# A change to a kernel

A Trainium2 kernel in Tile. Each change is traced through the code before it is run; then its result is given, and at the end why.

## The inputs

From the reference program:

~~~python
D_MODEL = 1024
BATCH = 1
SEQ = 1024
DEPTH = 1
N_GROUPS = 4
GROUP_W = D_MODEL // N_GROUPS
MIX_W = N_GROUPS * GROUP_W
HEADS = 4
HEAD_DIM = GROUP_W // HEADS
Q_BLOCK = 128
EPS = 1e-6
NSA_KV_DIM = HEAD_DIM
CMP_LEN = 32
CMP_STRIDE = 16
CMP_HIDDEN = 256
SLC_BLOCK = 64
SLC_TOPK = 16
WINDOW = 512
N_NSA_BRANCH = 3
DIFF_QK_DIM = HEAD_DIM // 2
DIFF_V_DIM = HEAD_DIM
RET_CHUNK = 128
SSM_HEAD_DIM = HEAD_DIM
SSM_HEADS = GROUP_W // SSM_HEAD_DIM
SSM_GROUPS = 2
SSM_STATE = 128
CONV_W = 4
CONV_CH = GROUP_W + 2 * SSM_GROUPS * SSM_STATE
SSM_CHUNK = 128
N_ALIBI_HEADS = 2 * HEADS
IN_W = sum(w for _, w in IN_LAYOUT)
kernel_name = "hymba_nsa_diff_retnet_ssd_trunk"
_first_inputs = setup_inputs
_narrow_inputs = setup_inputs
~~~

The reference program's inputs, by name, type and shape:

~~~text
x: float32 [1, 1024, 1024]
norm_w: float32 [1, 1024]
w_in: float32 [1, 1024, 3984]
w_out: float32 [1, 1024, 1024]
nsa_pe_k: float32 [1, 32, 64]
nsa_pe_v: float32 [1, 32, 64]
nsa_w_ck1: float32 [1, 2048, 256]
nsa_w_ck2: float32 [1, 256, 64]
nsa_w_cv1: float32 [1, 2048, 256]
nsa_w_cv2: float32 [1, 256, 64]
diff_lam_q1: float32 [1, 32]
diff_lam_k1: float32 [1, 32]
diff_lam_q2: float32 [1, 32]
diff_lam_k2: float32 [1, 32]
diff_subln_w: float32 [1, 64]
ret_gn_w: float32 [1, 256]
ssm_conv_w: float32 [1, 4, 768]
ssm_conv_b: float32 [1, 768]
ssm_dt_bias: float32 [1, 4]
ssm_A_log: float32 [1, 4]
ssm_D: float32 [1, 4]
ssm_norm_w: float32 [1, 256]
final_norm_w: float32 [1024]
~~~

## The kernel

This version passes the check below. Parts that the changes do not touch are left out, as marked.

~~~python
import math
from contextlib import ExitStack
import numpy as np
import concourse.bass as bass
import concourse.tile as tile
from concourse import mybir
from concourse._compat import with_exitstack
F32 = mybir.dt.float32
F32R = mybir.dt.float32r
BF16 = mybir.dt.bfloat16
AF = mybir.ActivationFunctionType
ALU = mybir.AluOpType
AX = mybir.AxisListType.X
PSUM = bass.MemoryType.PSUM
S = 1024
D = 1024
P = 128
NT = S // P
# ... lines 19 to 25 left out
OFF = {}
# ... lines 27 to 31 left out
    OFF[_n] = _o
    _o += _w
def shape_constants():
# ... lines 35 to 52 left out
    ret = np.concatenate([dec.reshape(P, -1), xi.reshape(P, -1), zeta, cd], axis=1)
# ... lines 54 to 65 left out
def merge(*streams):
    live = [[g, float(n), 0] for g, n in streams]
    while live:
        s = min(live, key=lambda e: e[2] / e[1])
        try:
            next(s[0])
            s[2] += 1
        except StopIteration:
            live.remove(s)
def run(g):
    for _ in g:
        pass
def chain(*gens):
    for g in gens:
        yield from g
@with_exitstack
def hybrid_trunk_kernel(ctx: ExitStack, tc: tile.TileContext, a, out, dbg=None):
    nc = tc.nc
    V, A, T, G, SP = nc.vector, nc.scalar, nc.tensor, nc.gpsimd, nc.sync
# ... lines 85 to 95 stand in the diff
    def sb(tag, shape, dt=F32):
        uid[0] += 1
        name = f"{tag}{uid[0]}"
        if tag in rings:
            return rings[tag].tile(shape, dt, name=name, padded_shape=[P] + list(shape[1:]))
        assert slots[tag], tag + " has no free slot"
        s = slots[tag].pop(0)
        t = s.tile(shape, dt, name=name)
        held[t.tensor.name] = (tag, s)
        return t
    def free(*tiles):
        for t in tiles:
            tag, s = held.pop(t.tensor.name)
# ... lines 109 to 115 stand in the diff
    def bc(ap, n):
        return ap[:, :, None].to_broadcast([ap.shape[0], ap.shape[1], n])
    tri = const("tri", [P, 3, P])
    SP.dma_start(tri, a["c_tri"].rearrange("p (a b) -> p a b", a=3))
    ident, tri_le, tri_gt = tri[:, 0, :], tri[:, 1, :], tri[:, 2, :]
# ... lines 121 to 124 left out
    for n, cnt in NVEC:
        vofs[n] = r
        src = a[n][0]
        if len(src.shape) == 1:
            src = src.rearrange("(r c) -> r c", c=P)
        elif src.shape[1] == 64:
            src = src.rearrange("(r two) c -> r (two c)", two=2)
        else:
            src = src.rearrange("w (r c) -> (w r) c", c=P)
# ... lines 134 to 143 left out
        xx = sb("P", [P, D])
# ... lines 145 to 148 left out
    pv = ps("mm", [P, P])
# ... lines 150 to 156 left out
    def rsqrt_mean(dst, ssq, n):
        V.tensor_scalar(dst, ssq, 1.0 / n, EPS, op0=ALU.mult, op1=ALU.add)
        G.tensor_tensor(dst, dst, mhalf[:, :dst.shape[-1]], op=ALU.pow)
    h_hi = [sb("h", [P, S], F32R) for _ in range(NK)]
    h_lo = [sb("h", [P, S], F32R) for _ in range(NK)]
    for u in range(2):
        for t in range(4 * u, 4 * u + 4):
            if u:
# ... lines 165 to 171 stand in the diff
            rsqrt_mean(ss[:, 1:2], ss[:, 0:1], D)
            V.tensor_scalar(xt[t], xt[t], ss[:, 1:2], None, op0=ALU.mult)
        for k in range(NK):
            pt = ps("PT", [P, 512])
            for q in range(4):
                T.transpose(pt[:, q * P:(q + 1) * P], xt[4 * u + q][:, k * P:(k + 1) * P], ident)
            hs = slice(u * 512, u * 512 + 512)
            A.activation(h_hi[k][:, hs], pt, AF.Copy, scale=vcol("norm_w", k))
# ... lines 180 to 186 stand in the diff
    m_causal, m_lower, m_causal_t = mk[:, 0:P], mk[:, P:2 * P], mk[:, 2 * P:3 * P]
    m_cmp = mk[:, 3 * P:].rearrange("p (i n) -> p i n", n=64)
    ident_bf = const("ident_bf", [P, P], BF16)
    V.tensor_copy(ident_bf, ident)
    ones = const("ones", [P, P])
    G.memset(ones, 1.0)
    cret = const("cret", [P, 512 + 256 + 4 + 2])
    SP.dma_start(cret, a["c_ret"])
# ... lines 195 to 197 left out
    def weights(w, cols):
        c = sum(n for _, n in cols)
        step = 8 if c <= 128 else 4
        parts = []
        for k0 in range(0, NK, step):
            raw = sb("wraw", [P, step, c])
            o = 0
            for off, n in cols:
                SP.dma_start(raw[:, :, o:o + n], w[:, k0:k0 + step, off:off + n])
# ... lines 207 to 213 stand in the diff
    def proj_t(cols, evac):
        w = weights(w_in, cols)
        for u in range(2):
            hs = slice(u * 512, u * 512 + 512)
            p = ps("mm", [P, 512])
            for k in range(NK):
                T.matmul(p, w[k][0], h_hi[k][:, hs], start=(k == 0), stop=False)
                T.matmul(p, w[k][1], h_hi[k][:, hs], start=False, stop=False)
                T.matmul(p, w[k][0], h_lo[k][:, hs], start=False, stop=(k == NK - 1))
                if k == 3:
                    yield
            evac(u, p)
            yield
    def proj_n(cols, evac):
        c = sum(n for _, n in cols)
        w = weights(w_in, cols)
        for t in range(NT):
            hs = slice(t * P, (t + 1) * P)
            p = ps("mm", [P, c])
            for k in range(NK):
                T.matmul(p, h_hi[k][:, hs], w[k][0], start=(k == 0), stop=False)
                T.matmul(p, h_hi[k][:, hs], w[k][1], start=False, stop=False)
                T.matmul(p, h_lo[k][:, hs], w[k][0], start=False, stop=(k == NK - 1))
            evac(t, p)
            yield
    def split(hi, lo, src, scale=1.0):
        A.activation(hi, src, AF.Copy, scale=scale)
        if scale == 1.0:
            V.tensor_tensor(lo, src, hi.bitcast(F32), op=ALU.subtract)
        else:
# ... lines 244 to 255 stand in the diff
    for i, n in enumerate(("diff_lam_q1", "diff_lam_k1", "diff_lam_q2", "diff_lam_k2")):
        SP.dma_start(lamt[:, i, :], a[n].to_broadcast([P, 32]))
    lam = const("lam", [P, 4])
    V.tensor_tensor(lamt[:, 0:3:2, :], lamt[:, 0:3:2, :], lamt[:, 1:4:2, :], op=ALU.mult)
    V.tensor_reduce(lam[:, 0:2], lamt[:, 0:3:2, :], axis=AX, op=ALU.add)
    A.activation(lam[:, 0:2], lam[:, 0:2], AF.Exp)
# ... lines 262 to 291 stand in the diff
            yield c0, e
            c0 = e
    def softmax_rows(s, n, nm, den, pt):
        V.tensor_reduce(nm, s[:, :n], axis=AX, op=ALU.max, negate=True)
        A.activation(pt[:, :n], s[:, :n], AF.Exp, bias=nm, scale=1.0, accum_out=den)
    def transposed_pv(o, blocks, first, last):
        done = 0
        i = 0
        while i < len(blocks):
            grp, cols = [], 0
# ... lines 302 to 306 left out
            pt = ps("PT", [P, 512])
# ... lines 308 to 310 left out
            hi, lo = sb("pth", [P, 512], F32R), sb("ptl", [P, 512], F32R)
            split(hi[:kk, :cols], lo[:kk, :cols], pt[:kk, :cols])
            for (vv, pb), c in grp:
                w = len(pb) * P
                oc = slice(pb[0][0], pb[0][0] + w)
                done += 1
                T.matmul(o[:, oc], vv, hi[:kk, c:c + w], start=(first and done == 1), stop=False)
                T.matmul(o[:, oc], vv, lo[:kk, c:c + w], start=False, stop=(last and done == len(blocks)))
            yield
    r0 = const("r0", [P, NT, 4])
# ... lines 321 to 329 stand in the diff
                n = (i + 1) * P
# ... lines 331 to 337 stand in the diff
                    T.matmul(s[:, i * P:n], ident_bf, m_causal, start=False, stop=True)
                    pp = sb("P", [P, S])
                    softmax_rows(s, n, st[:, m:m + 1], st[:, 2 + m:3 + m], pp)
                    pm.append(pp)
                V.tensor_scalar(st[:, 2:4], st[:, 2:4], 1e-30, None, op0=ALU.max)
                V.reciprocal(st[:, 4:6], st[:, 2:4])
                V.tensor_copy(r0[:, i, h:h + 1], st[:, 4:5])
                V.scalar_tensor_tensor(st[:, 6:7], st[:, 5:6], neglam, st[:, 2:3], op0=ALU.mult, op1=ALU.mult)
                V.scalar_tensor_tensor(pm[0][:, :n], pm[1][:, :n], st[:, 6:7], pm[0][:, :n],
                                       op0=ALU.mult, op1=ALU.add)
                pa.append(pm[0])
                yield
            o = ps("O", [P, 256])
# ... lines 351 to 364 stand in the diff
    def diff_finish():
        for t in range(NT):
            p = ps("PT", [P, 256])
            for j in range(2):
                T.transpose(p[:, j * P:(j + 1) * P], y_diff[j][:, t * P:(t + 1) * P], ident)
            y, sq, st = sb("t", [P, 4, 64]), sb("t", [P, 4, 64]), sb("sm", [P, 8])
            V.tensor_tensor(y, p.rearrange("p (h d) -> p h d", h=4), bc(r0[:, t, :], 64), op=ALU.mult)
            G.tensor_tensor(sq, y, y, op=ALU.mult)
            V.tensor_reduce(st[:, 0:4], sq, axis=AX, op=ALU.add)
            rsqrt_mean(st[:, 4:8], st[:, 0:4], 64)
            V.tensor_tensor(y, y, bc(st[:, 4:8], 64), op=ALU.mult)
            SP.dma_start(d_diff[t * P:(t + 1) * P, :].rearrange("p (h d) -> p h d", h=4), y)
            yield
        free(y_diff[0], y_diff[1])
    dtt = const("dtt", [P, 10, 32])
    ex = const("ex", [P, 3, 32])
    hst = const("hst", [P, 2, P])
    dskip = const("dskip", [P, 4])
    cwh = const("cwh", [P, 30])
    def ssd_prep():
        b = const("ssmb", [P, 8])
        SP.dma_start(b[:, 0:4], a["ssm_dt_bias"].to_broadcast([P, 4]))
        SP.dma_start(b[:, 4:8], a["ssm_A_log"].to_broadcast([P, 4]))
        SP.dma_start(dskip, a["ssm_D"].to_broadcast([P, 4]))
        V.tensor_scalar(cwh, vec[:, vofs["ssm_conv_w"]:vofs["ssm_conv_w"] + 30], 0.5, None, op0=ALU.mult)
        A.activation(b[:, 4:8], b[:, 4:8], AF.Exp)
        V.tensor_scalar(b[:, 4:8], b[:, 4:8], -1.0, None, op0=ALU.mult)
        u, w, e, r, s, s2, acc, dt, da, dd = [dtt[:, i, :] for i in range(10)]
        def hb(ap):
            return ap[:, None, :].to_broadcast([P, NT, 4])
        def v3(ap):
            return ap.rearrange("p (c h) -> p c h", h=4)
        V.tensor_tensor(v3(u), dtraw, hb(b[:, 0:4]), op=ALU.add)
        V.scalar_tensor_tensor(w, u, -1.0, u, op0=ALU.mult, op1=ALU.max)
        A.activation(e, w, AF.Exp, scale=-1.0)
        V.tensor_scalar(w, e, 2.0, None, op0=ALU.add)
        V.reciprocal(r, w)
        V.tensor_tensor(s, e, r, op=ALU.mult)
        V.tensor_tensor(s2, s, s, op=ALU.mult)
        V.tensor_scalar(acc, s2, 1.0 / 17, None, op0=ALU.mult)
        for d in (15, 13, 11, 9, 7, 5, 3):
            V.scalar_tensor_tensor(acc, acc, 1.0 / d, s2, op0=ALU.add, op1=ALU.mult)
        V.scalar_tensor_tensor(acc, acc, 1.0, s, op0=ALU.add, op1=ALU.mult)
        V.tensor_scalar(w, u, 0.0, None, op0=ALU.max)
        V.scalar_tensor_tensor(dt, acc, 2.0, w, op0=ALU.mult, op1=ALU.add)
        V.tensor_tensor(v3(da), v3(dt), hb(b[:, 4:8]), op=ALU.mult)
        p = ps("PT", [P, 96])
        T.matmul(p[:, 0:32], tri_le, da, start=True, stop=True)
        T.matmul(p[:, 32:64], tri_gt, da, start=True, stop=True)
        T.matmul(p[:, 64:96], ones, da, start=True, stop=True)
        A.activation(ex, p.rearrange("p (a c) -> p a c", a=3), AF.Exp)
# ... lines 416 to 454 stand in the diff
            xs = sb("t", [P, 2, 2, 64])
            V.tensor_tensor(xs[:, 0], xn, bc(dt[:, hc], 64), op=ALU.mult)
            G.tensor_tensor(xs[:, 1], xn, bc(dd[:, hc], 64), op=ALU.mult)
            tr = sb("t", [P, 2, P])
            for h in range(2):
                V.tensor_scalar(tr[:, h, :], tri_le, da[:, c * 4 + 2 * g + h:c * 4 + 2 * g + h + 1], None,
                                op0=ALU.mult)
            p2 = ps("PT", [P, 2, P])
            T.matmul(p2, tri_gt, tr, start=True, stop=False)
            T.matmul(p2, ident_bf, m_causal_t[:, None, :].to_broadcast([P, 2, P]), start=False, stop=True)
            seg = sb("t", [P, 2, P])
# ... lines 466 to 472 stand in the diff
            hv = hst[:, g, :].rearrange("p (h d) -> p h d", h=2)
            V.tensor_tensor(hv, hv, bc(ex[:, 2, hc], 64), op=ALU.mult)
            V.tensor_tensor(hst[:, g, :], hst[:, g, :], p3[:, 256:384], op=ALU.add)
            y = sb("t", [P, 2, 2, 64])
            V.tensor_tensor(y[:, 0], p3[:, 128:256].rearrange("p (h d) -> p h d", h=2), bc(ex[:, 0, hc], 64),
                            op=ALU.mult)
            G.tensor_tensor(y[:, 1], xn, bc(dskip[:, 2 * g:2 * g + 2], 64), op=ALU.mult)
            G.tensor_tensor(y[:, 0], y[:, 0], y[:, 1], op=ALU.add)
# ... lines 481 to 505 stand in the diff
            T.transpose(p1[:, 1, :], k, ident)
            for h in range(2):
                hs = slice(64 * h, 64 * h + 64)
                pw = p1[:, 0, :] if h == 0 else ps("PT", [P, P])
                T.matmul(pw, k[hs, :], q[hs, :], start=True, stop=True)
# ... lines 511 to 517 left out
            p2 = ps("PT", [P, 2, P])
# ... lines 519 to 523 left out
            for h in range(2):
                hs = slice(64 * h, 64 * h + 64)
# ... lines 526 to 528 left out
            st = sb("sm", [P, 8])
            pv = p2[:, 0, :].rearrange("p (h d) -> p h d", h=2)
            V.tensor_reduce(st[:, 0:2], pv, axis=AX, op=ALU.add)
            V.tensor_scalar(st[:, 0:2], st[:, 0:2], 1.0 / 64, None, op0=ALU.mult)
            V.tensor_tensor(o[:, 0], pv, bc(st[:, 0:2], 64), op=ALU.subtract)
            G.tensor_tensor(o[:, 1], o[:, 0], o[:, 0], op=ALU.mult)
            V.tensor_reduce(st[:, 2:4], o[:, 1], axis=AX, op=ALU.add)
            rsqrt_mean(st[:, 4:6], st[:, 2:4], 64)
# ... lines 537 to 559 stand in the diff
        for t in range(4):
            kb = 4 * u + t
            pt = ps("PT", [P, P])
# ... lines 563 to 585 stand in the diff
        A.activation(ev, p, AF.Copy)
# ... lines 587 to 593 stand in the diff
                SP.dma_start(kvs[n][64:128, 0:511], src[:, 1:512])
            else:
                SP.dma_start(kvs[n][64:128, 511:1023], src)
    k1c = const("k1c", [P, 64], F32R)
# ... lines 598 to 611 stand in the diff
                    s = src[:, :, 2 * jj:2 * jj + 1]
                else:
                    s = kvs[n][:, 16:1024].rearrange("p (n l) -> p n l", l=16)[:, :, 2 * jj - 16:2 * jj - 15]
                G.tensor_scalar(blk[:, jj, 0:63], s.rearrange("p n l -> p (n l)"),
# ... lines 616 to 630 stand in the diff
                V.tensor_tensor(hid[:, half, :], p, th[:, 0, :], op=ALU.mult)
                yield
            free(blk)
            p = ps("mm", [P, 64])
            if n == "k":
                for half in range(2):
                    T.matmul(p[0:64, :], w2[:, half, :], hid[:, half, :], start=(half == 0), stop=(half == 1))
# ... lines 638 to 640 left out
            else:
                for half in range(2):
                    T.matmul(p[0:64, :], hid[:, half, :], w2[:, half, :], start=(half == 0), stop=(half == 1))
                split(vvc[:, 0:64], vvc[:, 64:128], p[0:64, :])
            yield
    y_nsa = {}
    def gate_prep():
        A.activation(gates, gates, AF.Tanh, scale=0.5)
# ... lines 649 to 661 stand in the diff
                T.matmul(s[:, n, :], q2[h][:, qs], k2c, start=False, stop=(n == 1))
            V.tensor_reduce(st[:, 0:2], s, axis=AX, op=ALU.max, negate=True)
            V.tensor_scalar(st[:, 0:2], st[:, 0:2], 1e30, None, op0=ALU.min)
            pc = sb("t", [P, 2, 64])
            for n in range(2):
                A.activation(pc[:, n, :], s[:, n, :], AF.Exp, bias=st[:, n:n + 1], scale=1.0,
# ... lines 668 to 670 left out
            V.tensor_tensor(st[:, 4:6], st[:, 4:6], gates[:, i, 6 * hp:6 * hp + 6:3], op=ALU.mult)
            V.tensor_tensor(pc, pc, bc(st[:, 4:6], 64), op=ALU.mult)
            yield from transposed_pv(o, [(vvc, [(n * P, pc[:, n, :]) for n in range(2)])], True, False)
            for bi, b in enumerate(("win", "slc")):
                b0 = max(0, i - 4) if b == "win" else 0
                n = (i + 1 - b0) * P
# ... lines 677 to 683 stand in the diff
                        diag = c1 == n
                        T.matmul(s[:, c0:c1], q1[h][:, qs], k1[b][:, kc], start=True, stop=False)
                        T.matmul(s[:, c0:c1], q2[h][:, qs], k2[b][:, kc], start=False, stop=not (lower or diag))
# ... lines 687 to 690 left out
                    pt = sb("P", [P, S])
                    softmax_rows(s, n, st[:, m:m + 1], st[:, 2 + m:3 + m], pt)
                    pp.append(pt)
                V.tensor_scalar(st[:, 2:4], st[:, 2:4], 1e-30, None, op0=ALU.max)
                V.reciprocal(st[:, 4:6], st[:, 2:4])
# ... lines 696 to 702 stand in the diff
                yield from transposed_pv(o, blocks, False, b == "slc")
            tmp = sb("t", [P, P])
            for m in range(2):
                hs = slice(m * 64, m * 64 + 64)
                A.activation(tmp[hs, :], o[64:128, m * P:(m + 1) * P], AF.Copy)
                V.tensor_tensor(y_nsa[hp][hs, qs], o[0:64, m * P:(m + 1) * P], tmp[hs, :], op=ALU.add)
            yield
        for h in (2 * hp, 2 * hp + 1):
            free(q1[h], q2[h])
        if hp == 1:
# ... lines 713 to 725 stand in the diff
        th = sb("t", [P, 256])
        A.activation(th, p, AF.Tanh, scale=0.5)
        V.scalar_tensor_tensor(th, th, 1.0, p, op0=ALU.add, op1=ALU.mult)
        SP.dma_start(d_zs[t * P:(t + 1) * P, :], th)
    mix_hi, mix_lo = {}, {}
    def mix_tiles(ct):
# ... lines 732 to 738 stand in the diff
        mix_tiles(hp)
        for u in range(2):
# ... lines 741 to 747 stand in the diff
        wv = const("wv%d" % base, [P, 2])
        for j in range(2):
            s, f = scal(j)
# ... lines 751 to 760 stand in the diff
                for t in range(4):
                    A.activation(zr[:, t, :], yr[:, t, :], AF.Square, accum_out=st[:, t:t + 1])
                rsqrt_mean(st[:, 4:8], st[:, 0:4], 256)
                V.tensor_tensor(yr, yr, bc(st[:, 4:8], 256), op=ALU.mult)
                free(zr)
            for j in range(2):
                p = ps("PT", [P, 512])
                for t in range(4):
                    T.transpose(p[:, t * P:(t + 1) * P], yr[:, t, j * P:(j + 1) * P], ident)
                if base == 6:
                    A.activation(mix_hi[6 + j][:, us], p, AF.Copy, scale=wv[:, j:j + 1])
                    V.scalar_tensor_tensor(mix_lo[6 + j][:, us], p, wv[:, j:j + 1],
                                           mix_hi[6 + j][:, us].bitcast(F32), op0=ALU.mult, op1=ALU.subtract)
                else:
# ... lines 775 to 786 stand in the diff
        for c in range(4):
            w = weights(w_out, [(c * 256, 256)])
            cs = slice(c * 256, c * 256 + 256)
            for t in range(NT):
                hs = slice(t * P, (t + 1) * P)
                p = ps("mm" if t % 2 else "O", [P, 256])
# ... lines 793 to 798 left out
                A.activation(junk, res[t][:, cs], AF.Square, accum_out=sq[t][:, c:c + 1])
                if c == 3:
                    V.tensor_reduce(sq[t][:, 4:5], sq[t][:, 0:4], axis=AX, op=ALU.add)
                    rsqrt_mean(sq[t][:, 5:6], sq[t][:, 4:5], D)
                    V.scalar_tensor_tensor(res[t], res[t], sq[t][:, 5:6], fw, op0=ALU.mult, op1=ALU.mult)
                    SP.dma_start(out[0, hs, :], res[t])
# ... lines 805 to 842 stand in the diff
    run(mix_rows(2, d_diff, lambda j: (vcol("subln", 0), 0.5 * (1.0 - LAM_INIT))))
    for hp in range(2):
        run(mix_nsa(hp))
    run(out_proj())
# ... lines 847 to 849 left out
def kernel(**inputs):
    import concourse.bacc as bacc
    from concourse.bass_utils import run_bass_kernel_spmd
# ... lines 853 to 855 left out
    given.update(shape_constants())
    for n, v in given.items():
# ... lines 858 to 864 stand in the diff
~~~

## The check

Each version is built for the chip and then run in the instruction-level simulator with its race detector on. The run must end, and the outputs must be finite and agree with the reference within bounds. A version can fail by a data race, a semaphore race, a deadlock, NaN or inf, wrong values, a read of memory that it has not written, or a refusal by the build. The simulator fills memory that was never written with NaN and refuses most reads of bytes that still belong to an earlier tile. Tile gives a tile its slot at its first write; tiles of one tag take their slots in the order in which the code first writes them, while other ready work may be reordered; a deadlock over slots is found when the kernel is built.

## Change 1, to the kernel above

~~~diff
--- before.py
+++ after.py
@@ -85,11 +85,11 @@
     pool = ctx.enter_context(tc.tile_pool(name="sb", bufs=1))
     psum = ctx.enter_context(tc.tile_pool(name="ps", bufs=1, space=PSUM))
     dram = ctx.enter_context(tc.tile_pool(name="dr", bufs=1, space=bass.MemoryType.DRAM))
-    RINGS = dict(wraw=(1, 4352), whi=(2, 4352), wlo=(2, 4352), ev=(3, 2048), P=(5, 4096), pth=(2, 2048),
-                 ptl=(2, 2048), t=(6, 1024), sm=(32, 32))
-    SLOTS = dict(h=16, stk=8, vv=4, m=5)
+    RINGS = dict(wraw=(1, 4352), whi=(2, 4352), wlo=(2, 4352), ev=(4, 2048), P=(6, 4096), pth=(2, 2048),
+                 ptl=(2, 2048), t=(6, 1024), sm=(32, 32), cin=(2, 2080), ch=(3, 1536))
+    SLOTS = dict(h=16, b=13)
     rings = {n: pool.ring(b * sz, name="r_" + n) for n, (b, sz) in RINGS.items()}
-    slots = {n: [pool.ring(4128 if n == "m" else 4096, name=f"s_{n}{i}") for i in range(c)]
+    slots = {n: [pool.ring(4096, name=f"s_{n}{i}") for i in range(c)]
              for n, c in SLOTS.items()}
     held = {}
     uid = [0]
@@ -109,7 +109,7 @@
             slots[tag].append(s)
     def const(name, shape, dt=F32):
         return pool.tile(shape, dt, name=name, tag=name, bufs=1)
-    PSB = dict(S=2, PT=2, O=1, mm=1)
+    PSB = dict(S1=1, S2=1, PT=2, O=1, mm=2)
     def ps(tag, shape):
         uid[0] += 1
         return psum.tile(shape, F32, name=f"{tag}{uid[0]}", tag=tag, bufs=PSB[tag])
@@ -165,7 +165,7 @@
                 xx = sb("P", [P, D])
                 SP.dma_start(xx, x[t * P:(t + 1) * P, :])
                 xt.append(xx)
-            sq = sb("m", [P, D])
+            sq = sb("b", [P, D])
             ss = sb("sm", [P, 2])
             A.activation(sq, xt[t], AF.Square, accum_out=ss[:, 0:1])
             free(sq)
@@ -180,7 +180,7 @@
             V.scalar_tensor_tensor(h_lo[k][:, hs], pt, vcol("norm_w", k), h_hi[k][:, hs].bitcast(F32),
                                    op0=ALU.mult, op1=ALU.subtract)
     mk = const("mk", [P, 3 * P + NT * 64], BF16)
-    mkf = sb("m", [P, 3 * P + NT * 64])
+    mkf = sb("b", [P, 3 * P + NT * 64])
     SP.dma_start(mkf, a["c_masks"])
     G.tensor_scalar(mk, mkf, 1.0, 0.0, op0=ALU.mult, op1=ALU.add)
     free(mkf)
@@ -207,7 +207,7 @@
                 o += n
             hi = sb("whi", [P, step, c], F32R)
             lo = sb("wlo", [P, step, c], F32R)
-            G.tensor_scalar(hi, raw, 1.0, 0.0, op0=ALU.mult, op1=ALU.add)
+            A.activation(hi, raw, AF.Copy)
             G.tensor_tensor(lo, raw, hi.bitcast(F32), op=ALU.subtract)
             parts.append((hi, lo))
         return [(parts[k // step][0][:, k % step, :], parts[k // step][1][:, k % step, :]) for k in range(NK)]
@@ -244,12 +244,14 @@
             V.scalar_tensor_tensor(lo, src, scale, hi.bitcast(F32), op0=ALU.mult, op1=ALU.subtract)
     def move(dst, src):
         SP.dma_start(dst.bitcast(F32), src.bitcast(F32))
-    vvd = [sb("vv", [P, NT, P], F32R) for _ in range(4)]
     gates = const("gates", [P, NT, 12])
     dtraw = const("dtraw", [P, NT, 4])
+    d_vd = dram.tile([P, 4, NT, P], F32R, name="d_vd")
     def evac_n1(t, p):
-        for h in range(4):
-            split(vvd[h][:, t, 0:64], vvd[h][:, t, 64:128], p[:, h * 64:h * 64 + 64])
+        st = sb("ev", [P, 4, P], F32R)
+        pv = p[:, 0:256].rearrange("p (h d) -> p h d", h=4)
+        split(st[:, :, 0:64], st[:, :, 64:128], pv)
+        move(d_vd[:, :, t, :], st)
         V.tensor_copy(gates[:, t, :], p[:, 256:268])
         V.tensor_copy(dtraw[:, t, :], p[:, 268:272])
     lamt = sb("t", [P, 4, 32])
@@ -262,30 +264,35 @@
     V.tensor_tensor(lam[:, 2:3], lam[:, 1:2], lam[:, 0:1], op=ALU.subtract)
     V.tensor_scalar(lam[:, 2:3], lam[:, 2:3], -LAM_INIT, None, op0=ALU.add)
     neglam = lam[:, 2:3]
-    qa, ka = {}, {}
-    def evac_diff(kind, j):
-        store = qa if kind == "q" else ka
-        scale = 32.0 ** -0.5 if kind == "q" else 1.0
+    d_kaug = dram.tile([64, S], F32R, name="d_kaug")
+    d_qaug = dram.tile([8, 64, S], F32R, name="d_qaug")
+    G.dma_start(d_kaug, a["c_kaug"])
+    G.dma_start(d_qaug, a["c_qaug"])
+    qa, ka, vd = {}, {}, {}
+    def stack_store(name, n):
+        return dram.tile([2, n, S], F32R, name=name)
+    d_dq, d_dk, d_nq = (stack_store("d_" + n, 256) for n in ("dq", "dk", "nq"))
+    d_nk = stack_store("d_nk", P)
+    def evac_split(store, j, scale=1.0):
         def f(u, p):
             hi, lo = sb("ev", [P, 512], F32R), sb("ev", [P, 512], F32R)
             split(hi, lo, p, scale)
-            us = slice(u * 512, u * 512 + 512)
-            for m in range(4):
-                h = 2 * j + m // 2
-                if u == 0:
-                    d = sb("stk", [P, S], F32R)
-                    store[h, m % 2] = d
-                    G.dma_start(d[96:128, :], a["c_qaug"][4 + h, 0:32, :] if kind == "q" else a["c_kaug"][0:32, :])
-                d = store[h, m % 2]
-                ms = slice(32 * m, 32 * m + 32)
-                move(d[0:32, us], hi[ms, :])
-                if kind == "q":
-                    move(d[32:64, us], hi[ms, :])
-                    move(d[64:96, us], lo[ms, :])
-                else:
-                    move(d[32:64, us], lo[ms, :])
-                    move(d[64:96, us], hi[ms, :])
+            for i, e in enumerate((hi, lo)):
+                move(store[i, j * P:(j + 1) * P, u * 512:u * 512 + 512], e)
         return f
+    def load_diff(h):
+        vd[h] = sb("b", [P, NT, P], F32R)
+        move(vd[h], d_vd[:, h])
+        for m in range(2):
+            rs = slice(64 * h + 32 * m, 64 * h + 32 * m + 32)
+            q, k = sb("b", [P, S], F32R), sb("b", [P, S], F32R)
+            qa[h, m], ka[h, m] = q, k
+            for i, (a_, b_) in enumerate(((0, 0), (0, 1), (1, 0))):
+                ds_ = slice(32 * i, 32 * i + 32)
+                move(k[ds_, :], d_dk[b_, rs, :])
+                move(q[ds_, :], d_dq[a_, rs, :])
+            move(q[96:128, :], d_qaug[4 + h, 0:32, :])
+            move(k[96:128, :], d_kaug[0:32, :])
     def score_chunks(c0, c1):
         while c0 < c1:
             e = min(c1, (c0 // 512 + 1) * 512)
@@ -321,9 +328,14 @@
     y_diff = {}
     def diff_head(h):
         j, h2 = divmod(h, 2)
+        if h == 0:
+            load_diff(0)
         if h2 == 0:
-            y_diff[j] = sb("m", [P, S])
+            y_diff[j] = sb("b", [P, S])
         for ip in range(4):
+            if ip == 2 and h < 3:
+                need("diff1" if h else "diff0")
+                load_diff(h + 1)
             pair = (2 * ip, 2 * ip + 1)
             pa = []
             for i in pair:
@@ -331,7 +343,7 @@
                 st = sb("sm", [P, 8])
                 pm = []
                 for m in range(2):
-                    s = ps("S", [P, S])
+                    s = ps("S1", [P, 512]) if n <= 512 else ps("S2", [P, S])
                     for c0, c1 in score_chunks(0, n):
                         T.matmul(s[:, c0:c1], qa[h, m][:, i * P:(i + 1) * P], ka[h, m][:, c0:c1],
                                  start=True, stop=(c1 < n))
@@ -351,14 +363,14 @@
             blocks = []
             for kb in range(pair[1] + 1):
                 pb = [(n * P, pa[n][:, kb * P:(kb + 1) * P]) for n in range(2) if kb <= pair[n]]
-                blocks.append((vvd[h][:, kb, :], pb))
+                blocks.append((vd[h][:, kb, :], pb))
             yield from transposed_pv(o, blocks, True, True)
             tmp = sb("t", [P, 256])
             hs = slice(h2 * 64, h2 * 64 + 64)
             A.activation(tmp[hs, :], o[64:128, :], AF.Copy)
             V.tensor_tensor(y_diff[j][hs, ip * 256:(ip + 1) * 256], o[0:64, :], tmp[hs, :], op=ALU.add)
             yield
-        free(qa[h, 0], qa[h, 1], ka[h, 0], ka[h, 1], vvd[h])
+        free(qa[h, 0], qa[h, 1], ka[h, 0], ka[h, 1], vd[h])
     d_diff = dram.tile([S, 256], F32, name="d_diff")
     d_ret = dram.tile([S, 256], F32, name="d_ret")
     d_ssm = dram.tile([S, 256], F32, name="d_ssm")
@@ -416,39 +428,39 @@
         V.tensor_tensor(dd, dt, ex[:, 1, :], op=ALU.mult)
         V.memset(hst, 0.0)
         yield
-    conv_out = {}
+    d_conv = dram.tile([6, P, S], F32, name="d_conv")
     def evac_conv(i):
         st = {}
         def f(u, p):
+            cin = sb("cin", [P, 516])
             if u == 0:
-                st["cin"] = sb("m", [P, 4 + S])
-                conv_out[i] = sb("m", [P, S])
-                V.memset(st["cin"][:, 0:4], 0.0)
-            cin, o = st["cin"], conv_out[i]
-            b = u * 512
-            A.activation(cin[:, 4 + b:4 + b + 512], p, AF.Copy)
-            acc = o[:, b:b + 512]
-            A.activation(acc, cin[:, 4 + b:4 + b + 512], AF.Identity, bias=cwh[:, 24 + i:25 + i],
-                         scale=cwh[:, 18 + i:19 + i])
+                V.memset(cin[:, 0:4], 0.0)
+            else:
+                V.tensor_copy(cin[:, 0:4], st["cin"][:, 512:516])
+            st["cin"] = cin
+            A.activation(cin[:, 4:516], p, AF.Copy)
+            acc = sb("ev", [P, 512])
+            A.activation(acc, cin[:, 4:516], AF.Identity, bias=cwh[:, 24 + i:25 + i], scale=cwh[:, 18 + i:19 + i])
             for w in range(3):
-                V.scalar_tensor_tensor(acc, cin[:, 1 + w + b:1 + w + b + 512], cwh[:, 6 * w + i:6 * w + i + 1],
+                V.scalar_tensor_tensor(acc, cin[:, 1 + w:513 + w], cwh[:, 6 * w + i:6 * w + i + 1],
                                        acc, op0=ALU.mult, op1=ALU.add)
             th = sb("ev", [P, 512])
             A.activation(th, acc, AF.Tanh)
             V.scalar_tensor_tensor(acc, th, 1.0, acc, op0=ALU.add, op1=ALU.mult)
-            if u == 1:
-                free(cin)
+            SP.dma_start(d_conv[i, :, u * 512:u * 512 + 512], acc)
         return f
     def ssd_group(g):
-        xT, bT, cT = conv_out[g], conv_out[2 + g], conv_out[4 + g]
         dt, da, dd = dtt[:, 7, :], dtt[:, 8, :], dtt[:, 9, :]
         for c in range(NT):
             cs = slice(c * P, (c + 1) * P)
             hc = slice(c * 4 + 2 * g, c * 4 + 2 * g + 2)
+            ch = sb("ch", [P, 3, P])
+            SP.dma_start(ch, d_conv[g:6:2, :, cs].rearrange("a p c -> p a c"))
+            xT, bT, cT = ch[:, 0, :], ch[:, 1, :], ch[:, 2, :]
             p1 = ps("PT", [P, 384])
-            T.transpose(p1[:, 0:128], xT[:, cs], ident)
-            T.transpose(p1[:, 128:256], bT[:, cs], ident)
-            T.matmul(p1[:, 256:384], bT[:, cs], cT[:, cs], start=True, stop=True)
+            T.transpose(p1[:, 0:128], xT, ident)
+            T.transpose(p1[:, 128:256], bT, ident)
+            T.matmul(p1[:, 256:384], bT, cT, start=True, stop=True)
             xb = sb("t", [P, 2, P])
             A.activation(xb, p1[:, 0:256].rearrange("p (a c) -> p a c", a=2), AF.Copy)
             xn = xb[:, 0, :].rearrange("p (h d) -> p h d", h=2)
@@ -466,7 +478,7 @@
             A.activation(seg, p2, AF.Exp)
             V.tensor_tensor(seg, p1[:, None, 256:384].to_broadcast([P, 2, P]), seg, op=ALU.mult)
             p3 = ps("PT", [P, 384])
-            T.matmul(p3[:, 128:256], cT[:, cs], hst[:, g, :], start=True, stop=True)
+            T.matmul(p3[:, 128:256], cT, hst[:, g, :], start=True, stop=True)
             T.matmul(p3[:, 256:384], xb[:, 1, :], xs[:, 1], start=True, stop=True)
             for h in range(2):
                 T.matmul(p3[:, h * 64:h * 64 + 64], seg[:, h, :], xs[:, 0, h, :], start=True, stop=True)
@@ -481,25 +493,27 @@
             V.tensor_tensor(y[:, 0], p3[:, 0:128].rearrange("p (h d) -> p h d", h=2), y[:, 0], op=ALU.add)
             SP.dma_start(d_ssm[cs, g * P:(g + 1) * P].rearrange("p (h d) -> p h d", h=2), y[:, 0])
             yield
-        free(xT, bT, cT)
-    rq, rk, rv = {}, {}, {}
-    def evac_copy(store, j):
+    d_rqk = dram.tile([2, 2, P, S], F32, name="d_rqk")
+    d_rv = dram.tile([S, 256], F32, name="d_rv")
+    def evac_rqk(i, j):
         def f(u, p):
-            if u == 0:
-                store[j] = sb("m", [P, S])
-            A.activation(store[j][:, u * 512:u * 512 + 512], p, AF.Copy)
+            e = sb("ev", [P, 512])
+            A.activation(e, p, AF.Copy)
+            SP.dma_start(d_rqk[i, j, :, u * 512:u * 512 + 512], e)
         return f
     def evac_rv(t, p):
-        if t % 4 == 0:
-            rv[t // 4] = sb("m", [P, 4, 256])
-        A.activation(rv[t // 4][:, t % 4, :], p, AF.Copy)
+        e = sb("ev", [P, 256])
+        A.activation(e, p, AF.Copy)
+        SP.dma_start(d_rv[t * P:(t + 1) * P, :], e)
     sbd = const("sbd", [P, P])
     def ret_pair(j):
         V.memset(sbd, 0.0)
         for c in range(NT):
             cs = slice(c * P, (c + 1) * P)
-            q, k = rq[j][:, cs], rk[j][:, cs]
-            v = rv[c // 4][:, c % 4, j * P:(j + 1) * P]
+            ch = sb("ch", [P, 3, P])
+            SP.dma_start(ch[:, 0:2, :], d_rqk[:, j, :, cs].rearrange("a p c -> p a c"))
+            SP.dma_start(ch[:, 2, :], d_rv[cs, j * P:(j + 1) * P])
+            q, k, v = ch[:, 0, :], ch[:, 1, :], ch[:, 2, :]
             v3 = v.rearrange("p (h d) -> p h d", h=2)
             w = sb("t", [P, 2, P])
             p1 = ps("PT", [P, 2, P])
@@ -537,23 +551,15 @@
             V.tensor_tensor(o[:, 0], o[:, 0], bc(st[:, 4:6], 64), op=ALU.mult)
             SP.dma_start(d_ret[cs, j * P:(j + 1) * P].rearrange("p (h d) -> p h d", h=2), o[:, 0])
             yield
-        free(rq[j], rk[j])
-        if j == 1:
-            free(rv[0], rv[1])
     q1, q2, k1, k2 = {}, {}, {}, {}
     vvs = {}
-    def evac_nsa_k(u, p):
-        hi, lo = sb("ev", [P, 512], F32R), sb("ev", [P, 512], F32R)
-        split(hi, lo, p)
-        us = slice(u * 512, u * 512 + 512)
-        for b, n in enumerate(("slc", "win")):
-            if u == 0:
-                k1[n], k2[n] = sb("vv", [P, S], F32R), sb("vv", [P, S], F32R)
-                G.dma_start(k2[n][64:128, :], a["c_kaug"])
-            bs = slice(64 * b, 64 * b + 64)
-            move(k1[n][0:64, us], hi[bs, :])
-            move(k1[n][64:128, us], lo[bs, :])
-            move(k2[n][0:64, us], hi[bs, :])
+    def load_nsa_k(n):
+        bs = slice(64, 128) if n == "win" else slice(0, 64)
+        k1[n], k2[n] = sb("b", [P, S], F32R), sb("b", [P, S], F32R)
+        move(k1[n][0:64, :], d_nk[0, bs, :])
+        move(k1[n][64:128, :], d_nk[1, bs, :])
+        move(k2[n][0:64, :], d_nk[0, bs, :])
+        move(k2[n][64:128, :], d_kaug)
     def evac_nsa_v(u, p):
         vt = sb("ev", [P, 512])
         A.activation(vt, p, AF.Copy)
@@ -563,23 +569,15 @@
             T.transpose(pt, vt[:, t * P:(t + 1) * P], ident)
             for b, n in enumerate(("slc", "win")):
                 if kb == 0:
-                    vvs[n] = sb("m", [P, NT, P], F32R)
+                    vvs[n] = sb("b", [P, NT, P], F32R)
                 split(vvs[n][:, kb, 0:64], vvs[n][:, kb, 64:128], pt[:, b * 64:b * 64 + 64])
-    def evac_nsa_q(j):
-        def f(u, p):
-            hi, lo = sb("ev", [P, 512], F32R), sb("ev", [P, 512], F32R)
-            split(hi, lo, p, 0.125)
-            us = slice(u * 512, u * 512 + 512)
-            for h2 in range(2):
-                h = 2 * j + h2
-                if u == 0:
-                    q1[h], q2[h] = sb("stk", [P, S], F32R), sb("stk", [P, S], F32R)
-                    G.dma_start(q2[h][64:128, :], a["c_qaug"][h])
-                hs = slice(64 * h2, 64 * h2 + 64)
-                move(q1[h][0:64, us], hi[hs, :])
-                move(q1[h][64:128, us], hi[hs, :])
-                move(q2[h][0:64, us], lo[hs, :])
-        return f
+    def load_nsa_q(h):
+        q1[h], q2[h] = sb("b", [P, S], F32R), sb("b", [P, S], F32R)
+        hs = slice(64 * h, 64 * h + 64)
+        move(q1[h][0:64, :], d_nq[0, hs, :])
+        move(q1[h][64:128, :], d_nq[0, hs, :])
+        move(q2[h][0:64, :], d_nq[1, hs, :])
+        move(q2[h][64:128, :], d_qaug[h])
     kvs = {}
     def evac_cmp(u, p):
         ev = sb("ev", [P, 512])
@@ -587,7 +585,7 @@
         b = u * 512
         for i, n in enumerate("kv"):
             if u == 0:
-                kvs[n] = sb("m", [P, S])
+                kvs[n] = sb("b", [P, S])
             src = ev[64 * i:64 * i + 64, :]
             SP.dma_start(kvs[n][0:64, b:b + 512], src)
             if u == 0:
@@ -598,14 +596,14 @@
     k2c = const("k2c", [P, 64], F32R)
     vvc = const("vvc", [64, P], F32R)
     def compress():
+        w2, hid = const("cw2", [P, 2, 64]), const("chid", [P, 2, 64])
         G.dma_start(k2c[64:128, :], a["c_kaugc"])
         for n in "kv":
-            blk = sb("m", [P, 16, 64])
+            blk = sb("b", [P, 16, 64])
             V.memset(blk[:, :, 63:64], 0.0)
             src = kvs[n][:, 0:1008].rearrange("p (n l) -> p n l", l=16)
             pe = vofs["nsa_pe_" + n]
             w1 = a["nsa_w_c%s1" % n][0].rearrange("(j p) c -> p j c", p=P)
-            w2 = sb("t", [P, 2, 64])
             SP.dma_start(w2, a["nsa_w_c%s2" % n][0].rearrange("(j p) c -> p j c", p=P))
             for jj in range(16):
                 if jj < 8:
@@ -616,15 +614,15 @@
                                 vec[:, pe + jj:pe + jj + 1], None, op0=ALU.add)
             free(kvs[n])
             yield
-            hid = sb("t", [P, 2, 64])
             for half in range(2):
                 p = ps("mm", [P, 64])
-                for q in range(4):
-                    wt = sb("whi" if q % 2 else "wlo", [P, 4, P])
-                    SP.dma_start(wt, w1[:, 4 * q:4 * q + 4, half * P:(half + 1) * P])
-                    for jj in range(4):
-                        T.matmul(p, wt[:, jj, :], blk[:, 4 * q + jj, :], start=(q + jj == 0),
-                                 stop=(q == 3 and jj == 3))
+                for q in range(2):
+                    wt = sb("b", [P, 8, P])
+                    SP.dma_start(wt, w1[:, 8 * q:8 * q + 8, half * P:(half + 1) * P])
+                    for jj in range(8):
+                        T.matmul(p, wt[:, jj, :], blk[:, 8 * q + jj, :], start=(q + jj == 0),
+                                 stop=(q == 1 and jj == 7))
+                    free(wt)
                 th = sb("t", [P, 2, 64])
                 A.activation(th[:, 0, :], p, AF.Tanh, scale=0.5)
                 V.tensor_scalar(th[:, 0, :], th[:, 0, :], 0.5, 0.5, op0=ALU.mult, op1=ALU.add)
@@ -649,13 +647,13 @@
         V.tensor_scalar(gates, gates, 0.5, 0.5, op0=ALU.mult, op1=ALU.add)
         yield
     def nsa_pair(hp):
-        y_nsa[hp] = sb("m", [P, S])
+        y_nsa[hp] = sb("b", [P, S])
         for i in range(NT):
             qs = slice(i * P, (i + 1) * P)
             heads = (2 * hp, 2 * hp + 1)
             o = ps("O", [P, 256])
             st = sb("sm", [P, 8])
-            s = ps("S", [P, 2, 64])
+            s = ps("S1", [P, 2, 64])
             T.matmul(s, ident_bf, m_cmp[:, i:i + 1, :].to_broadcast([P, 2, 64]), start=True, stop=False)
             for n, h in enumerate(heads):
                 T.matmul(s[:, n, :], q1[h][:, qs], k1c, start=False, stop=False)
@@ -677,7 +675,7 @@
                 st = sb("sm", [P, 8])
                 pp = []
                 for m, h in enumerate(heads):
-                    s = ps("S", [P, S])
+                    s = ps("S1", [P, 512]) if n <= 512 else ps("S2", [P, S])
                     for c0, c1 in score_chunks(0, n):
                         kc = slice(b0 * P + c0, b0 * P + c1)
                         lower = b == "win" and i >= 4 and c0 == 0
@@ -696,7 +694,7 @@
                 gi = 6 * hp + (2 if b == "win" else 1)
                 V.tensor_tensor(st[:, 4:6], st[:, 4:6], gates[:, i, gi:gi + 4:3], op=ALU.mult)
                 for m in range(2):
-                    G.tensor_scalar(pp[m][:, :n], pp[m][:, :n], st[:, 4 + m:5 + m], None, op0=ALU.mult)
+                    (G if m else V).tensor_scalar(pp[m][:, :n], pp[m][:, :n], st[:, 4 + m:5 + m], None, op0=ALU.mult)
                 yield
                 blocks = [(vvs[b][:, b0 + kb, :], [(m * P, pp[m][:, kb * P:(kb + 1) * P]) for m in range(2)])
                           for kb in range(n // P)]
@@ -713,13 +711,13 @@
             for b in ("win", "slc"):
                 free(k1[b], k2[b], vvs[b])
     z = {}
+    d_z = dram.tile([6, P, S], F32, name="d_z")
     def evac_z(ct):
         def f(u, p):
-            if u == 0:
-                z[ct] = sb("stk", [P, S])
             th = sb("ev", [P, 512])
             A.activation(th, p, AF.Tanh, scale=0.5)
-            V.scalar_tensor_tensor(z[ct][:, u * 512:u * 512 + 512], th, 1.0, p, op0=ALU.add, op1=ALU.mult)
+            V.scalar_tensor_tensor(th, th, 1.0, p, op0=ALU.add, op1=ALU.mult)
+            SP.dma_start(d_z[ct, :, u * 512:u * 512 + 512], th)
         return f
     d_zs = dram.tile([S, 256], F32, name="d_zs")
     def evac_zs(t, p):
@@ -732,7 +730,8 @@
         mix_hi[ct], mix_lo[ct] = sb("h", [P, S], F32R), sb("h", [P, S], F32R)
     def gated_split(ct, us, src, scal):
         pr = sb("ev", [P, 512])
-        V.scalar_tensor_tensor(pr, src, scal, z[ct][:, us], op0=ALU.mult, op1=ALU.mult)
+        SP.dma_start(pr, d_z[ct, :, us])
+        V.scalar_tensor_tensor(pr, src, scal, pr, op0=ALU.mult, op1=ALU.mult)
         A.activation(mix_hi[ct][:, us], pr, AF.Copy)
         G.tensor_tensor(mix_lo[ct][:, us], pr, mix_hi[ct][:, us].bitcast(F32), op=ALU.subtract)
     def mix_nsa(hp):
@@ -741,7 +740,7 @@
             us = slice(u * 512, u * 512 + 512)
             gated_split(hp, us, y_nsa[hp][:, us], 0.5)
             yield
-        free(y_nsa[hp], z[hp])
+        free(y_nsa[hp])
     def mix_rows(base, src, scal):
         for j in range(2):
             mix_tiles(base + j)
@@ -751,10 +750,10 @@
             V.tensor_scalar(wv[:, j:j + 1], s, f, None, op0=ALU.mult)
         for u in range(2):
             us = slice(u * 512, u * 512 + 512)
-            yr = sb("m", [P, 4, 256])
+            yr = sb("b", [P, 4, 256])
             SP.dma_start(yr, src[us, :].rearrange("(t p) c -> p t c", p=P))
             if base == 6:
-                zr = sb("m", [P, 4, 256])
+                zr = sb("b", [P, 4, 256])
                 SP.dma_start(zr, d_zs[us, :].rearrange("(t p) c -> p t c", p=P))
                 V.scalar_tensor_tensor(yr, yr, 0.5, zr, op0=ALU.mult, op1=ALU.mult)
                 st = sb("sm", [P, 8])
@@ -775,12 +774,10 @@
                     gated_split(base + j, us, p, wv[:, j:j + 1])
                 yield
             free(yr)
-        if base != 6:
-            free(z[base], z[base + 1])
     def out_proj():
-        fw = sb("m", [P, D])
+        fw = sb("b", [P, D])
         SP.dma_start(fw, a["final_norm_w"][None, :].to_broadcast([P, D]))
-        res = [sb("P" if t < 5 else "vv", [P, D]) for t in range(NT)]
+        res = [sb("P" if t < 5 else "b", [P, D]) for t in range(NT)]
         for t in range(NT):
             SP.dma_start(res[t], x[t * P:(t + 1) * P, :])
         sq = [const("osq%d" % t, [P, 8]) for t in range(NT)]
@@ -805,38 +802,72 @@
                 yield
     def cols(name, i=0):
         return [(OFF[name] + i * P, P)]
+    def pt(name, j, evac):
+        return proj_t(cols(name, j), evac)
     run(proj_n([(OFF["diff_v"], 256), (OFF["gate"], 12), (OFF["dt"], 4)], evac_n1))
-    run(proj_t(cols("diff_q"), evac_diff("q", 0)))
-    run(proj_t(cols("diff_k"), evac_diff("k", 0)))
-    def ssm_stream():
-        yield from ssd_prep()
-        for g in range(2):
-            for i in (g, 2 + g, 4 + g):
-                yield from proj_t(cols("xbc", i), evac_conv(i))
-            yield from ssd_group(g)
-    run(chain(diff_head(0), diff_head(1)))
-    run(ssm_stream())
-    run(proj_t(cols("diff_q", 1), evac_diff("q", 1)))
-    run(proj_t(cols("diff_k", 1), evac_diff("k", 1)))
-    run(chain(diff_head(2), diff_head(3)))
-    run(diff_finish())
-    run(proj_n([(OFF["ret_v"], 256)], evac_rv))
-    for j in range(2):
-        run(proj_t(cols("ret_q", j), evac_copy(rq, j)))
-        run(proj_t(cols("ret_k", j), evac_copy(rk, j)))
-        run(ret_pair(j))
-    run(proj_n([(OFF["ssm_z"], 256)], evac_zs))
-    run(proj_t([(OFF["k_cmp"], 128)], evac_cmp))
-    run(compress())
-    run(proj_t([(OFF["k_slc"], 64), (OFF["k_win"], 64)], evac_nsa_k))
-    run(proj_t([(OFF["v_slc"], 64), (OFF["v_win"], 64)], evac_nsa_v))
-    run(gate_prep())
-    for j in range(2):
-        run(proj_t(cols("nsa_q", j), evac_nsa_q(j)))
-        run(nsa_pair(j))
-    for ct, n in ((2, "diff_z"), (4, "ret_z"), (0, "nsa_z")):
+    run(pt("diff_q", 0, evac_split(d_dq, 0, 32.0 ** -0.5)))
+    run(pt("diff_k", 0, evac_split(d_dk, 0)))
+    conv = {i: pt("xbc", i, evac_conv(i)) for i in range(6)}
+    done = set()
+    def projections():
+        run(ssd_prep())
+        run(gate_prep())
+        yield from conv[0]
+        yield from conv[2]
+        yield from conv[4]
+        done.add("conv0")
+        yield from pt("diff_q", 1, evac_split(d_dq, 1, 32.0 ** -0.5))
+        yield from pt("diff_k", 1, evac_split(d_dk, 1))
+        done.add("diff1")
+        yield from conv[1]
+        yield from conv[3]
+        yield from conv[5]
+        done.add("conv1")
+        yield from proj_n([(OFF["ret_v"], 256)], evac_rv)
         for j in range(2):
-            run(proj_t(cols(n, j), evac_z(ct + j)))
+            yield from pt("ret_q", j, evac_rqk(0, j))
+            yield from pt("ret_k", j, evac_rqk(1, j))
+        done.add("ret")
+        yield from proj_t([(OFF["k_cmp"], 128)], evac_cmp)
+        done.add("cmp")
+        yield from proj_t([(OFF["k_slc"], 64), (OFF["k_win"], 64)], evac_split(d_nk, 0))
+        yield from pt("nsa_q", 0, evac_split(d_nq, 0, 0.125))
+        yield from proj_t([(OFF["v_slc"], 64), (OFF["v_win"], 64)], evac_nsa_v)
+        yield from pt("nsa_q", 1, evac_split(d_nq, 1, 0.125))
+        done.add("nsa")
+        yield from proj_n([(OFF["ssm_z"], 256)], evac_zs)
+        for ct, n in ((4, "ret_z"), (2, "diff_z"), (0, "nsa_z")):
+            for j in range(2):
+                yield from pt(n, j, evac_z(ct + j))
+    proj = projections()
+    done.add("diff0")
+    def need(what):
+        while what not in done:
+            next(proj)
+    def consumers():
+        for h in range(4):
+            if h == 2:
+                need("conv0")
+                yield from ssd_group(0)
+            yield from diff_head(h)
+        need("conv1")
+        yield from ssd_group(1)
+        need("ret")
+        yield from ret_pair(0)
+        yield from ret_pair(1)
+        need("cmp")
+        yield from compress()
+        yield from diff_finish()
+        need("nsa")
+        for n in ("win", "slc"):
+            load_nsa_k(n)
+        load_nsa_q(0)
+        load_nsa_q(1)
+        yield from nsa_pair(0)
+    merge((consumers(), 200), (proj, 108))
+    load_nsa_q(2)
+    load_nsa_q(3)
+    run(nsa_pair(1))
     free(*h_hi, *h_lo)
     run(mix_rows(6, d_ssm, lambda j: (vcol("ssm_norm_w", j), 1.0)))
     run(mix_rows(4, d_ret, lambda j: (vcol("ret_gn_w", j), 0.5)))
@@ -858,7 +889,7 @@
         arrays[f"in_{n}_dram"] = v
         aps[n] = nc.dram_tensor(f"in_{n}_dram", v.shape, mybir.dt.from_np(v.dtype), kind="ExternalInput").ap()
     out = nc.dram_tensor("out_0_dram", (1, S, D), F32, kind="ExternalOutput").ap()
-    with tile.TileContext(nc) as tc:
+    with tile.TileContext(nc, schedule_with_timeline_sim=True) as tc:
         hybrid_trunk_kernel(tc, aps, out)
     r = run_bass_kernel_spmd(nc, [arrays], core_ids=[0])
     return r.results[0]["out_0_dram"]
~~~

### Trace

1. Hunks in order.
- RINGS/SLOTS: `ev` 3→4, `P` 5→6, new rings `cin` (2×2080) and `ch` (3×1536); `stk`, `vv`, `m` become one tag `b` with 13 slots of 4096 bytes.
- PSB: `S` splits into `S1` (1 buffer) and `S2` (1 buffer); `mm` 1→2.
- `sq`, `mkf` move to `b`.
- `weights`: the `hi` copy moves from GpSimd to ScalarE.
- `evac_n1`: stages through `ev` into DRAM `d_vd`.
- `evac_diff` becomes `evac_split` (DRAM `d_dq`, `d_dk`, `d_nq`, `d_nk`) plus `load_diff`; casting DMAs fill `d_kaug`, `d_qaug`.
- `diff_head`: `load_diff(0)`, prefetch at `ip == 2` behind `need`; scores in `S1`/`S2`; `vd[h]`.
- `evac_conv` and `ssd_group`: `cin` ring, `d_conv`, `ch`.
- Retention: `d_rqk`, `d_rv`, `ch`.
- NSA: `load_nsa_k`, `load_nsa_q`; `vvs`, `kvs`, `blk`, `wt`, `y_nsa` on `b`; `w2`, `hid` const; `S1`/`S2`; one scaling moves to VectorE.
- `evac_z`/`gated_split` go through `d_z`; `mix_rows` and `out_proj` use `b`.
- Driver: `projections()` merged with `consumers()`; `schedule_with_timeline_sim=True`.

2. PSUM. Old: S 2×2 banks + PT 2 + O 1 + mm 1 = 8. New: S1 1 + S2 2 + PT 2 + O 1 + mm 2 = 8. It fits exactly.

3. SBUF per partition, in bytes. Old rings: 4352+8704+8704+6144+20480+4096+4096+6144+1024 = 63744. Old slots: 65536+32768+16384+20640 = 135328. Total 199072. New rings: 63744+2048+4096+4160+4608 = 78656. New slots: 65536+53248 = 118784. Total 197440, plus `cw2` and `chid` 1024 = 198464. That is 608 bytes below the passing total. Tile sizes: `cin` 2064 ≤ 2080; `ch` 1536; `st` [P,4,P] 2048; `wt` [P,8,P] 4096; `blk` 4096; `mkf` 3584. The 4112-byte `cin` no longer uses a slot.

4. Interleaving. `merge` picks the smaller count/weight, so `proj` advances 0.54 steps per consumer step. `need` calls `next(proj)` from inside `consumers`, never from inside `proj`, so the generator is not re-entered. Steps taken by `need` are not counted by `merge`, so `proj` runs ahead. `proj_t` yields 4 times, `proj_n` 8. Actual `proj` positions: conv0 flagged after 12, diff1 20, conv1 32, ret 56, cmp 60, `kvs` allocated at step 58, `vvs` at step 70, nsa flagged after 76.

Consumer yields: in `diff_head`, `ip` has 2 score yields, the groups of `transposed_pv`, and 1 tail. The grouping lines are left out; assuming 512-column groups gives 1, 2, 3, 4, so 22 per head. Heads 0, 1 end at 44, `ssd_group(0)` at 52, heads 2, 3 at 96. At 96 `proj` is near 52 plus the forced extra.

5. Does `need("diff1")` force an extra? Head 1, `ip == 2` is consumer step 22+9 = 31, with `proj` near 17; it is forced to 21, an extra of about 4. At consumer 96 the actual position is about 56.

6. Can `b` run dry (`assert slots[tag]`)? Head 0: 5 (`vd`, 2q, 2k) + `y_diff[0]` = 6; prefetch 11; free 5 → 6. Head 1: 11 → 6. Head 2: `y_diff[1]` 7; prefetch 12; free → 7. Prefetch of head 3 lasts from consumer 61 to 74, `proj` about 37 to 44, far before `kvs` at 58. Head 3 holds 7, ending at 2. `kvs` +2 = 4. `ssd_group(1)` and `ret_pair` run to consumer 120, `proj` about 69 to 70, so `vvs` +2 = 6. `compress`: `blk` 7, free `kvs[n]`, `wt` transient; peak 7. After `diff_finish` only `vvs` (2) remain. K loads 4, Q loads 4, `y_nsa[0]`: 11. `nsa_pair(0)` frees 4 → 7; loads 4 and `y_nsa[1]` → 12; the end leaves 2. `mix_rows(6)` +2; `out_proj` 4. Peak 12 of 13.

7. DRAM writers before readers. `load_diff(0)`, `load_diff(1)` read rows 0..127 of `d_dq`/`d_dk`, written by the two `run(pt(..., 0, ...))`. `load_diff(2)` (rows 128..191) follows `need("diff1")`, flagged only after both halves are evacuated. `d_conv[g:6:2]` gives 0,2,4 after conv0 and 1,3,5 after conv1. `d_rqk`, `d_rv` follow `need("ret")`; `d_nk`, `d_nq` (256 rows, `hs` up to 256) follow `need("nsa")`. `d_z`, `d_zs` are read after `merge` exhausts `proj`. `load_diff` pairs q = hi,hi,lo with k = hi,lo,hi, as before; `load_nsa_k` takes slc 0:64 and win 64:128, matching the column order. `gates`, `dtraw` are written by the first `run`. `cwh` comes from `ssd_prep`, ahead of `conv[0]`. `d_qaug[4 + h]` reaches index 7 of 8.

8. Ring lifetimes across yields. `cin` of u=0 is read at u=1; only `evac_conv` allocates `cin`, two tiles per ring of 2×2080, so both halves coexist. `cin[:, 0:4]` at u=1 holds tokens 508..511; tap `1+w` matches the old offset. `ev` users hold at most two tiles with no yield between. `t` tiles: `w2`, `hid` crossed yields and are now const; `pc` is consumed inside the first group of `transposed_pv`. `projections` takes `t` only in `evac_zs`, closed before its yield. `P`: `pa` plus `pm` is at most 4 live of 6, and `proj` takes none. `wt` left `whi`/`wlo`, so a projection's weights (one part, or two for `c > 128`, ring depth 2 each) are untouched by `compress`.

9. PSUM slots across yields. `proj_t` yields at `k == 3` holding one `mm` tile open. `compress` then takes the second `mm` slot, in another bank, and finishes it before yielding (`V.tensor_tensor(hid..., p, ...)` precedes the yield; the final `p` is consumed by `split`; the "k" evacuation lines are left out). With two slots a later `mm` tile always has a releasable predecessor. `O` is held across yields but only by consumers. `PT`: `ssd_group` has `p1`, `p2` live, and `p3` follows the read of `p1`; `evac_nsa_v` is atomic between yields.

10. `S1`/`S2` with one buffer. For m=0, `s` is read by `softmax_rows` into `pp`; m=1 reuses the slot after release, with no later read of the first `s`. In `nsa_pair` the compressed `s` [P,2,64] is finished by the `Exp` before the window scores take `S1` at i=0..3 (n = 128..512); i=4..7 have n ≥ 640 and use `S2`. The cost is serialisation, not a cycle.

11. Operand legality. ScalarE writing F32R already occurs in `split` and `h_hi`; here the source is SBUF. The casts into F32R DRAM are issued from GpSimd, the queue that the Trainium skill's "DMA: Bandwidth & Descriptors" names for casting. `move` bitcasts both sides to F32, so SP copies do not cast. `split` on `pv` has one PSUM input. `V.scalar_tensor_tensor(pr, src, scal, pr)` is exactly in place; SBUF inputs start at partition 0. The rearranges in the `ch` loads are on the DRAM side. How the builder treats a `bitcast` DMA into a tile later read as F32R is the same route as the old `move`, now with a DRAM hop that only copies already rounded bits.

12. Weighing. No certain fault was found. The riskiest new accesses are the `d_dq`/`d_dk` rows 128..255 in `load_diff`, closed by `need("diff1" if h else "diff0")`, and the `b` count, peak 12 of 13. Residual risks: a slot deadlock under the new scheduler option, or a refusal of the DRAM-to-DRAM casting DMA. The version is expected to pass.

Verdict before the run: it passes the check (chance of passing: 66 in 100).

### Result

The version passed the check.

## Why change 1 passed

A near version read memory that it had not written, or went out of bounds:

~~~text
RuntimeError: Attempt to read data for sbuf tensor cwh_353 (id: 64) accessed memory that's uninitialized
~~~

From that version to this one:

~~~diff
--- before.py
+++ after.py
@@ -811,10 +811,10 @@
     done = set()
     def projections():
+        run(ssd_prep())
+        run(gate_prep())
         yield from conv[0]
         yield from conv[2]
         yield from conv[4]
         done.add("conv0")
-        run(ssd_prep())
-        run(gate_prep())
         yield from pt("diff_q", 1, evac_split(d_dq, 1, 32.0 ** -0.5))
         yield from pt("diff_k", 1, evac_split(d_dk, 1))
~~~

The change replaces the sequential driver with a merged one, so each buffer needs its writer traced before its first reader. `cwh` is an easy place to lose that order.

Its only printed writer is in `ssd_prep`: `V.tensor_scalar(cwh, vec[...], 0.5, None, op0=ALU.mult)`. Its readers are in `evac_conv`: `bias=cwh[:, 24 + i:25 + i], scale=cwh[:, 18 + i:19 + i]` and the three taps `cwh[:, 6 * w + i:6 * w + i + 1]`. No `need` flag covers it.

What protects it is `run(ssd_prep())` standing first in `projections()`, ahead of `yield from conv[0]`. In the earlier kernel, `yield from ssd_prep()` at the top of `ssm_stream` did the same job.

The near version places `run(ssd_prep())` after `done.add("conv0")`. The evacuations of `conv[0]`, `conv[2]` and `conv[4]` then read `cwh` before the code writes it, and the run stops with "sbuf tensor cwh_353 ... uninitialized". The message does not name the instruction; the reader is likely the `AF.Identity` activation of `conv[0]` at `u == 0`, the first read traced.

The rule comes from the code and the message: a write traced after a read does not supply that read. Neither version was run on the chip.

The trace in hindsight. Step 7 decided it, with "`cwh` comes from `ssd_prep`, ahead of `conv[0]`", though step 12 did not rank this among the riskiest accesses. The byte totals (199072, 198464), the `proj` positions and the `b` peak of 12 of 13 recount correctly.

Steps 4 to 6 rest on a guessed grouping in the left-out lines of `transposed_pv`, as does step 8's claim about `pc`. Step 9 rests partly on the left-out "k" evacuation.

The result settles the two doubts of step 12 for the build and the simulator: no slot deadlock under `schedule_with_timeline_sim=True`, and no refusal of the DRAM-to-DRAM casting DMAs. Chip behaviour is not run.

To carry over. When a driver of generators is reordered or merged, find the writer of every `const` tile that a setup routine fills, and check that it is traced before the first reader, including readers inside evacuation callbacks that no `need` flag guards.
